# A change to a kernel

A Trainium2 kernel in Tile. Each change is traced through the code before it is run; then its result is given, and at the end why.

## The inputs

From the reference program:

~~~python
D_MODEL = 1024
BATCH = 1
SEQ = 256
DEPTH = 2
N_MIXERS = 2
N_POOL_LAYERS = (DEPTH + 1) // 2
N_MOBA_LAYERS = DEPTH // 2
POOL_WINDOWS = (2, 4, 8, 16)
N_POOL_GROUPS = len(POOL_WINDOWS)
POOL_GROUP = D_MODEL // N_POOL_GROUPS
HEAD_DIM = 64
N_HEADS = D_MODEL // HEAD_DIM
MOBA_BLOCK = 256
MOBA_TOPK = 3
Q_CHUNK = 128
NUM_BUCKETS = 32
MAX_DISTANCE = 1024
D_FF = 4 * D_MODEL
EPS = 1e-6
kernel_name = "hybrid_pool_moba_adaln_block"
_drawn_inputs = setup_inputs
def setup_inputs(seed: int = 0) -> dict:
    key = jax.random.key(seed)
    ks = jax.random.split(key, 16)
    f32 = jnp.float32
    D = D_MODEL
    nrm = lambda k, shape, s: jax.random.normal(k, shape, f32) * s
    return {
        "x": nrm(ks[0], (BATCH, SEQ, D), 1.0),
        "c": nrm(ks[1], (BATCH, D), 1.0),
        "rel_bias": nrm(ks[2], (NUM_BUCKETS, N_HEADS), 0.5),
        "w_mod": nrm(ks[3], (DEPTH, D, 6 * D), 0.5 * D ** -0.5),
        "b_mod": nrm(ks[4], (DEPTH, 6 * D), 0.02),
        "norm_mix": 1.0 + nrm(ks[5], (DEPTH, D), 0.02),
        "norm_mlp": 1.0 + nrm(ks[6], (DEPTH, D), 0.02),
        "w_pool": nrm(ks[7], (N_POOL_LAYERS, N_POOL_GROUPS, POOL_GROUP, POOL_GROUP), POOL_GROUP ** -0.5),
        "pool_scale": 1.0 + nrm(ks[8], (N_POOL_LAYERS, D), 0.05),
        "w_qkv": nrm(ks[9], (N_MOBA_LAYERS, D, 3 * D), D ** -0.5),
        "w_o": nrm(ks[10], (N_MOBA_LAYERS, D, D), D ** -0.5),
        "w_up": nrm(ks[11], (DEPTH, D, D_FF), D ** -0.5),
        "w_down": nrm(ks[12], (DEPTH, D_FF, D), D_FF ** -0.5),
        "norm_final": 1.0 + nrm(ks[13], (D,), 0.02),
    }
def setup_inputs(seed=0):
    import zlib
    import numpy as np
    out = dict(_drawn_inputs(seed))
    spreads = {}
    factors = {'norm_mix': 8.0,
     'norm_mlp': 4.482,
     'pool_scale': 4.186,
     'norm_final': 7.333,
     'rel_bias': 5.39}
    for name, (base, spread) in spreads.items():
        noise = np.random.default_rng([zlib.crc32(name.encode()), seed]).standard_normal(out[name].shape)
        drawn = base * np.exp(spread * noise) if base else spread * noise
        out[name] = __import__('jax').numpy.asarray(drawn.astype(out[name].dtype))
    for name, factor in factors.items():
        out[name] = (out[name] * factor).astype(out[name].dtype)
    return out
~~~

## The kernel

This version passes the check below.

~~~python
from collections import deque
from contextlib import ExitStack
import concourse.bass as bass
import concourse.tile as tile
from concourse import mybir
from concourse._compat import with_exitstack
F32 = mybir.dt.float32
F32R = mybir.dt.float32r
AF = mybir.ActivationFunctionType
ALU = mybir.AluOpType
AX = mybir.AxisListType
PSUM = bass.MemoryType.PSUM
P = 128
S = 256
D = 1024
KD = D // P
FF = 4 * D
KF = FF // P
H = 16
DH = 64
NP = H // 2
WINDOWS = (2, 4, 8, 16)
PAD = 8
EPS = 1e-6
NBUCKET = 32
REV = P - 1 + S
MASKED = -1e30
TPC = 16
HALF = TPC // 2
LO = S + 2
V_BMOD = 0
V_NMIX = V_BMOD + 2 * 6 * KD
V_NMLP = V_NMIX + 2 * KD
V_PSC = V_NMLP + 2 * KD
V_NF = V_PSC + KD
V_C = V_NF + KD
V_RC = V_C + KD
V_ID = V_RC + 4 * 16
V_PICK = V_ID + P
V_ALL = V_PICK + 32
GROUPS = (3, 2, 1, 0)
PAIRS = {f"sh{j}": ((0, 1, j), (0, 0, j)) for j in range(4)}
PAIRS |= {"g32": ((0, 2, 3), (0, 2, 2)), "g10": ((0, 2, 1), (0, 2, 0))}
PAIRS |= {f"mlp{j}": ((0, 4, j), (0, 3, j)) for j in range(1)}
PAIRS |= {f"shift{j}": ((0, 3, j),) for j in (1, 2)}
BY_VECTOR = {"g10", "shift1", "shift2"}
G_UP0, G_UP1, G_QKV, G_WO = 14, 4, 4, 5
def k_major_first(ns, kt, g):
    return [(n, k) for k in range(kt) for n in ns[:g]] + [(n, k) for n in ns[g:] for k in range(kt)]
UP_ORDER = [k_major_first(list(range(KF)), KD, g) for g in (G_UP0, G_UP1)]
DN_ORDER = k_major_first(list(range(KD)), KF, 0)
QKV_SEQ = [(0, 0), (0, 1)]
for _p in range(1, NP):
    QKV_SEQ += [(_p, 0), (_p, 1), (_p - 1, 2)]
QKV_SEQ += [(NP - 1, 2)]
QKV_ORDER = k_major_first([3 * p + j for p, j in QKV_SEQ], KD, G_QKV)
WO_ORDER = k_major_first(list(range(KD)), KD, G_WO)
UP_STEPS = KF * KD // HALF
DN_STEPS = UP_STEPS
QKV_STEPS = 3 * NP * KD // HALF
WO_STEPS = KD * KD // HALF
STEP_DN0 = UP_STEPS
STEP_QKV = STEP_DN0 + DN_STEPS
STEP_WO = STEP_QKV + QKV_STEPS
STEP_UP1 = STEP_WO + WO_STEPS
STEP_DN1 = STEP_UP1 + UP_STEPS
N_STEPS = STEP_DN1 + DN_STEPS
def spread(first, last, n):
    return [first + (last - first) * i // n for i in range(n)]
LATE_MODS = [(0, 5, 0), (1, 1, 0), (0, 5, 1), (1, 1, 1), (0, 5, 2), (1, 1, 2), (0, 5, 3), (1, 1, 3)]
LATE_MODS += [(1, m, j) for m in (0, 2, 4, 3, 5) for j in range(4)]
LATE_STEPS = (
    spread(17, STEP_DN0, 4)
    + spread(STEP_DN0, STEP_QKV - 2, 12)
    + spread(STEP_QKV + 7, STEP_WO - 1, 8)
    + spread(STEP_DN1 - 4, STEP_DN1 + 18, 4)
)
AHEAD = 3
PAIR_GAP = 8
N2_AT, N3_AT = 16, 18
RAW_BUFS = 5
HEAD_STEPS = 12
def load_order():
    order = []
    def pair(name):
        order.extend(("c", name, i) for i in range(2))
    for j in GROUPS:
        pair(f"sh{j}")
        order.append(("p", j))
    pair("g32")
    pair("g10")
    pair("mlp0")
    order.extend([("w0a",), ("w0b",), ("w", 1)])
    order.extend([("m", 0, 4, 1), ("c", "shift1", 0), ("w", 2), ("w", 3), ("m", 0, 4, 2), ("c", "shift2", 0)])
    order.extend([("w", 4), ("m", 0, 4, 3), ("m", 0, 3, 3), ("w", 5)])
    late = 0
    for h in range(HEAD_STEPS - AHEAD, N_STEPS):
        while late < len(LATE_STEPS) and LATE_STEPS[late] <= h:
            order.append(("m",) + LATE_MODS[late])
            late += 1
        if (h + AHEAD) % 2 == 0 and h + AHEAD < N_STEPS:
            order.append(("w", (h + AHEAD) // 2))
    return order
LOADS = load_order()
@with_exitstack
def tile_hybrid_pool_moba(
    ctx: ExitStack,
    tc: tile.TileContext,
    xT: bass.AP,
    c: bass.AP,
    small: bass.AP,
    rel_bias: bass.AP,
    w_mod: bass.AP,
    w_pool: bass.AP,
    w_all: bass.AP,
    onehot: bass.AP,
    out: bass.AP,
):
    nc = tc.nc
    const = ctx.enter_context(tc.tile_pool(name="const", bufs=1))
    raw_p = ctx.enter_context(tc.tile_pool(name="raw", bufs=RAW_BUFS))
    split_p = ctx.enter_context(tc.tile_pool(name="split", bufs=AHEAD + 1))
    xp = ctx.enter_context(tc.tile_pool(name="xp", bufs=1))
    act = ctx.enter_context(tc.tile_pool(name="act", bufs=1))
    tmp = ctx.enter_context(tc.tile_pool(name="tmp", bufs=2))
    dram = ctx.enter_context(tc.tile_pool(name="dram", bufs=1, space=bass.MemoryType.DRAM))
    ps = ctx.enter_context(tc.tile_pool(name="ps", bufs=8, space=PSUM))
    ctx.enter_context(tc.manual_schedule())
    def bank(name):
        return ps.tile([P, 512], F32, tag="ps", name=name)
    def al_tile(shape, name, dt=F32):
        return act.tile(shape, dt, tag="al", bufs=KF, name=name)
    def hl_tile(name):
        return act.tile([P, 2 * S + 4], F32R, tag="hl", bufs=KD, name=name)
    loaded = {}
    n_issued = [0]
    def raw_tile(name):
        return raw_p.tile([P, TPC * P], F32, tag="raw", name="raw_" + name)
    def issue():
        i = n_issued[0]
        if i == len(LOADS):
            return
        n_issued[0] += 1
        key = LOADS[i]
        half = HALF * P
        if key[0] == "p":
            t = al_tile([P, 4 * P], f"wp{key[1]}")
            nc.sync.dma_start(t, w_pool[0][:, key[1] * 4 * P : (key[1] + 1) * 4 * P])
        elif key[0] == "w0a":
            t = loaded["w", 0] = raw_tile("w_0")
            nc.sync.dma_start(t[:, :half], w_all[0][:, :half])
        elif key[0] == "w0b":
            t = loaded["w", 0]
            nc.sync.dma_start(t[:, half:], w_all[0][:, half:])
        else:
            if key[0] == "c":
                layer, m, j = PAIRS[key[1]][key[2]]
                src = w_mod[layer, m * 4 + j]
            else:
                src = w_mod[key[1], key[2] * 4 + key[3]] if key[0] == "m" else w_all[key[1]]
            t = raw_tile("_".join(str(a) for a in key))
            nc.sync.dma_start(t, src)
        loaded[key] = t
        if n_issued[0] < len(LOADS) and LOADS[n_issued[0]][0] in ("p", "w0b"):
            issue()
    vec = const.tile([P, V_ALL], F32, name="vec")
    nc.sync.dma_start(vec, small)
    x = xp.tile([P, KD, S], F32, name="x")
    xs = [x[:, k] for k in range(KD)]
    nc.scalar.dma_start(x, xT.rearrange("p (a b) -> p a b", a=KD))
    for _ in range(RAW_BUFS):
        issue()
    ident = vec[:, V_ID : V_ID + P]
    pick = vec[:, V_PICK : V_PICK + 32]
    rc = vec[:, V_RC : V_RC + 64].rearrange("p (a b) -> p a b", a=4)
    ones = const.tile([P, 1], F32, name="ones")
    nc.vector.memset(ones, 1.0)
    epsc = const.tile([P, 1], F32, name="epsc")
    nc.vector.memset(epsc, EPS)
    warm = const.tile([P, 1], F32, name="warm")
    nc.scalar.activation(warm, ones, AF.Silu)
    ccol = const.tile([P, KD], F32, name="ccol")
    nc.scalar.activation(ccol, vec[:, V_C : V_C + KD], AF.Silu)
    nc.scalar.activation(warm, ones, AF.Sqrt)
    cact = const.tile([P, D], F32, name="cact")
    rb = const.tile([NBUCKET, H], F32, name="rb")
    nc.gpsimd.dma_start(rb, rel_bias)
    oh = const.tile([NBUCKET, S], F32, name="oh")
    nc.gpsimd.dma_start(oh, onehot)
    brow = const.tile([H, REV], F32, name="brow")
    nc.gpsimd.memset(brow[:, : P - 1], MASKED)
    ready = deque()
    def split_hi(h, between=None):
        raw = loaded["w", h // 2][:, h % 2 * HALF * P : (h % 2 + 1) * HALF * P]
        hi = split_p.tile([P, HALF * P], F32R, tag="whi", name=f"w{h}_hi")
        if between is None:
            nc.scalar.copy(hi, raw)
        else:
            a = HALF // 2 * P
            nc.scalar.copy(hi[:, :a], raw[:, :a])
            between()
            nc.scalar.copy(hi[:, a:], raw[:, a:])
        return raw, hi
    def split_lo(h, raw, hi):
        lo = split_p.tile([P, HALF * P], F32R, tag="wlo", name=f"w{h}_lo")
        nc.vector.tensor_sub(lo, raw, hi.bitcast(F32))
        if h % 2 == 1:
            issue()
        ready.extend((hi[:, t * P : (t + 1) * P], lo[:, t * P : (t + 1) * P]) for t in range(HALF))
    def split(h):
        if h < N_STEPS:
            split_lo(h, *split_hi(h))
    def mm_wide(b, w, hl, start, stop):
        hi, lo = w
        nc.tensor.matmul(b, hi, hl[:, : 2 * S], start=start, stop=False)
        nc.tensor.matmul(b[:, S:], lo, hl[:, :S], start=False, stop=stop)
    def mm_sum(dst, w, xh, xl, start, stop):
        hi, lo = w
        nc.tensor.matmul(dst, hi, xh, start=start, stop=False)
        nc.tensor.matmul(dst[:, :S], hi, xl, start=False, stop=False)
        nc.tensor.matmul(dst, lo, xh, start=False, stop=stop)
    def mm_sums(todo):
        for i in range(3):
            for dst, w, xh, xl, start, stop in todo:
                nc.tensor.matmul(
                    dst, w[i // 2], xl if i == 1 else xh, start=start and i == 0, stop=stop and i == 2
                )
    mods = {(i, m): const.tile([P, KD], F32, name=f"mod{i}_{m}") for i in range(2) for m in range(6)}
    known = set()
    def mod_bias(layer, m, j):
        b0 = V_BMOD + (layer * 6 + m) * KD + 2 * j
        return vec[:, b0 : b0 + 2]
    def mod_dve(key, a):
        layer, m, j = key
        raw = loaded[("m",) + key].rearrange("p (a b) -> p a b", a=2)
        dst = mods[layer, m][:, 2 * j : 2 * j + 2]
        nc.vector.scalar_tensor_tensor(
            raw[:, a], raw[:, a], 1.0, cact, op0=ALU.mult, op1=ALU.mult, accum_out=dst[:, a : a + 1]
        )
        if a == 1:
            nc.vector.tensor_add(dst, dst, mod_bias(*key))
            known.add(key)
            issue()
    def pair_mm(name, i, region):
        whole = name in BY_VECTOR
        nk = KD if whole else KD // 2
        w = loaded["c", name, i].rearrange("p (k q n) -> p k q n", k=nk, q=4)
        cols = slice(0, 64) if whole else slice(0, P)
        for k in range(nk):
            c0 = k if whole else i * nk + k
            for q in range(4):
                nc.tensor.matmul(
                    region[32 * q : 32 * q + 32, cols], ccol[:, c0 : c0 + 1].to_broadcast([P, 32]), w[:, k, q],
                    start=c0 == 0, stop=c0 == KD - 1, skip_group_check=True,
                )
        issue()
    def pair_out(name, i, region):
        key = PAIRS[name][i]
        layer, m, j = key
        base = 0 if name in BY_VECTOR else 64 * i
        for a in range(2):
            t = tmp.tile([P, 32], F32, tag="pk", bufs=4, name="pk")
            nc.vector.scalar_tensor_tensor(
                t, region[:, base + a * 32 : base + (a + 1) * 32], mod_bias(*key)[:, a : a + 1], pick,
                op0=ALU.add, op1=ALU.mult, accum_out=mods[layer, m][:, 2 * j + a : 2 * j + a + 1],
            )
        known.add(key)
    def mod(*key):
        for a in range(2):
            mod_dve(key, a)
            yield
    junk = [bank("junk")]
    fill = act.tile([P, 2, S], F32, tag="T", bufs=NP, name="fill")[:, 0]
    nc.vector.memset(fill, 1.0)
    def keep_warm(n):
        for _ in range(n):
            nc.tensor.matmul(junk[0][:, :S], fill[:, :P], fill, start=True, stop=True)
    def weave(*streams):
        streams = list(streams)
        while streams:
            for g in list(streams):
                try:
                    next(g)
                except StopIteration:
                    streams.remove(g)
    def gain(layer, m, v0, g, j0=0, j1=KD):
        assert all((layer, m, j) in known for j in range(j0 // 2, j1 // 2))
        v = v0 + layer * KD
        nc.vector.scalar_tensor_tensor(
            g[:, j0:j1], mods[layer, m][:, j0:j1], 1.0, vec[:, v + j0 : v + j1], op0=ALU.add, op1=ALU.mult
        )
    def modv(layer, m, k=None):
        assert all((layer, m, j) in known for j in (range(4) if k is None else (k // 2,))), (layer, m)
        return mods[layer, m]
    class Rms:
        def __init__(self, name):
            self.name = name
            self.bank = None
            self.sq = {}
            self.acc = None
        def square(self, k):
            if k == 0:
                t = self.acc = xp.tile([P, S], F32, tag="ssq", bufs=1, name=f"{self.name}_acc")
            else:
                t = self.sq[k] = tmp.tile([P, S], F32, tag="sq", bufs=3, name=f"{self.name}_sq{k}")
            nc.scalar.activation(t, xs[k], AF.Square)
        def fold(self, k):
            if k > 0:
                nc.vector.tensor_add(self.acc, self.acc, self.sq.pop(k))
        def sums(self, sq, stop):
            first = self.bank is None
            if first:
                self.bank = bank(f"{self.name}_rms")
            for t in range(2):
                nc.tensor.matmul(
                    self.bank[:, t : t + 1], sq[:, t * P : (t + 1) * P], ones, start=first and t == 0, stop=stop,
                    skip_group_check=True,
                )
        def rstd(self):
            n = self.name
            s = tmp.tile([P, 2], F32, tag="s", name=f"{n}_s")
            nc.scalar.activation(s, self.bank[:, :2], AF.Sqrt, scale=1.0 / D, bias=epsc)
            v = tmp.tile([P, 2], F32, tag="v", name=f"{n}_v")
            nc.vector.tensor_scalar(v, self.bank[:, :2], -0.5 / D, -0.5 * EPS, op0=ALU.mult, op1=ALU.add)
            y = tmp.tile([P, 2], F32, tag="y", name=f"{n}_y")
            nc.vector.reciprocal(y, s)
            q = tmp.tile([P, 2], F32, tag="q", name=f"{n}_q")
            nc.vector.tensor_mul(q, y, y)
            nc.vector.tensor_mul(q, q, v)
            self.r = tmp.tile([P, 2], F32, tag="r", name=f"{n}_r")
            nc.vector.scalar_tensor_tensor(self.r, q, 1.5, y, op0=ALU.add, op1=ALU.mult)
        def spread(self):
            for t in range(2):
                nc.tensor.matmul(
                    self.bank[:, S + t * P : S + (t + 1) * P], self.r[:, t : t + 1].to_broadcast([P, P]), ident,
                    start=True, stop=True,
                )
            return self.bank[:, S : 2 * S]
        def to_sbuf(self):
            R = tmp.tile([P, S], F32, tag="R", bufs=2, name=f"{self.name}_R")
            nc.scalar.copy(R, self.bank[:, S : 2 * S])
            return R
    class WideRms:
        def __init__(self, name):
            self.name = name
            self.bank = None
        def sums(self, sq, stop):
            first = self.bank is None
            if first:
                self.bank = bank(f"{self.name}_rms")
            nc.tensor.matmul(self.bank[:, :S], fill[:, :P], sq, start=first, stop=stop)
        def rstd(self):
            n = self.name
            def row(part, tag="u", bufs=5):
                return tmp.tile([P, S], F32, tag=tag, bufs=bufs, name=f"{n}_{part}")
            total = self.bank[:, :S]
            s, v, y, q, R = row("s"), row("v"), row("y"), row("q"), row("R", "R", 2)
            nc.scalar.activation(s, total, AF.Sqrt, scale=1.0 / D, bias=epsc)
            nc.vector.tensor_scalar(v, total, -0.5 / D, -0.5 * EPS, op0=ALU.mult, op1=ALU.add)
            nc.vector.reciprocal(y, s)
            nc.vector.tensor_mul(q, y, y)
            nc.vector.tensor_mul(q, q, v)
            nc.vector.scalar_tensor_tensor(R, q, 1.5, y, op0=ALU.add, op1=ALU.mult)
            return R
    def scaled(k, R, name):
        t = al_tile([P, S], f"{name}_xr{k}")
        nc.vector.tensor_mul(t, xs[k], R)
        return t
    def unnormed(name, k, gs):
        t = hl_tile(f"{name}_raw{k}")
        nc.scalar.activation(t[:, :S], xs[k], AF.Copy, scale=gs[:, k : k + 1])
        nc.vector.scalar_tensor_tensor(
            t[:, LO : LO + S], xs[k], gs[:, k : k + 1], t[:, :S].bitcast(F32), op0=ALU.mult, op1=ALU.subtract
        )
        return t
    def shift_columns(t, k, sh):
        nc.scalar.copy(t[:, S : S + 1], sh[:, k : k + 1])
        nc.vector.tensor_sub(t[:, S + 1 : LO], sh[:, k : k + 1], t[:, S : S + 1].bitcast(F32))
    def unnormed_out(b, R, name):
        u = tmp.tile([P, S], F32, tag="u", bufs=5, name=f"{name}_u")
        nc.vector.tensor_mul(u, b[:, :S], R)
        e = tmp.tile([P, 1], F32, tag="b", bufs=4, name=f"{name}_b")
        nc.vector.tensor_reduce(e, b[:, S:LO], axis=AX.X, op=ALU.add)
        return u, e
    def residual(b, k, gate):
        t = tmp.tile([P, S], F32, tag="rt", name="rt")
        nc.scalar.activation(t, b[:, S:], AF.Copy, scale=gate[:, k : k + 1])
        nc.vector.tensor_add(t, t, xs[k])
        nc.vector.scalar_tensor_tensor(xs[k], b[:, :S], gate[:, k : k + 1], t, op0=ALU.mult, op1=ALU.add)
    def residual_sum(src, k, gate):
        nc.vector.scalar_tensor_tensor(xs[k], src, gate[:, k : k + 1], xs[k], op0=ALU.mult, op1=ALU.add)
    rms = Rms("n0")
    sq = [al_tile([P, 2, S], f"n0_sq{i}") for i in range(4)]
    keep_warm(13)
    for i in range(4):
        nc.scalar.activation(sq[i], x[:, 2 * i : 2 * i + 2], AF.Square)
    pms = [bank("pma"), bank("pmb")]
    region = {}
    for i, name in enumerate(["sh3", "sh2", "sh1", "sh0", "g32", ("g10", 0), ("g10", 1), "mlp0"]):
        region[name] = pms[i % 2][:, i // 2 * P : (i // 2 + 1) * P]
    nc.vector.tensor_add(sq[0], sq[0], sq[1])
    nc.vector.tensor_add(sq[2], sq[2], sq[3])
    pair_mm("sh3", 0, region["sh3"])
    for i in (0, 2):
        for a in range(2):
            rms.sums(sq[i][:, a], (i, a) == (2, 1))
    gs = const.tile([P, KD], F32, name="gs0_1")
    def pad_tile(name, clear):
        t = al_tile([P, 2, PAD + S], name)
        if clear:
            nc.gpsimd.memset(t[:, :, :PAD], 0.0)
        return t
    pads = [pad_tile(f"ph{g}", True) for g in range(4)]
    pd = [None] * 4
    def mixer(g):
        w = WINDOWS[g]
        gain(0, 1, V_NMIX, gs, 2 * g, 2 * g + 2)
        sh = mods[0, 0]
        h = pads[g]
        for a in range(2):
            k = 2 * g + a
            nc.scalar.activation(
                h[:, a, PAD:], xr[g][:, a], AF.Identity, bias=sh[:, k : k + 1], scale=gs[:, k : k + 1]
            )
        yield
        cur, step = h, 1
        while step < w:
            nxt = pad_tile(f"win{g}_{step}", 2 * step < w)
            nc.vector.tensor_add(nxt[:, :, PAD:], cur[:, :, PAD:], cur[:, :, PAD - step : PAD + S - step])
            yield
            cur, step = nxt, 2 * step
        pd[g] = al_tile([P, 2, S], f"pd{g}")
        nc.vector.scalar_tensor_tensor(
            pd[g], cur[:, :, PAD:], 1.0 / w, h[:, :, PAD:], op0=ALU.mult, op1=ALU.subtract
        )
        e = tmp.tile([P, 2, 16], F32, tag="pe", name=f"pe{g}")
        nc.vector.tensor_mul(
            e[:, :, : w - 1], cur[:, :, PAD : PAD + w - 1], rc[:, g : g + 1, : w - 1].to_broadcast([P, 2, w - 1])
        )
        nc.vector.tensor_sub(pd[g][:, :, : w - 1], e[:, :, : w - 1], h[:, :, PAD : PAD + w - 1])
    pools = {}
    def pool_products(g):
        b = pools[g] = bank(f"pool{g}")
        wp = loaded["p", g].rearrange("p (t n) -> p t n", t=4)
        for n in range(2):
            for k in range(2):
                nc.tensor.matmul(
                    b[:, n * S : (n + 1) * S], wp[:, 2 * n + k], pd[g][:, k], start=k == 0, stop=k == 1
                )
    g1 = const.tile([P, KD], F32, name="g1p")
    n1 = WideRms("n1")
    sq1 = {}
    def pool_out(g):
        cols = slice(2 * g, 2 * g + 2)
        nc.vector.tensor_mul(g1[:, cols], mods[0, 2][:, cols], vec[:, V_PSC + 2 * g : V_PSC + 2 * g + 2])
        for n in (1, 0):
            residual_sum(pools[g][:, n * S : (n + 1) * S], 2 * g + n, g1)
            sq1[2 * g + n] = al_tile([P, S], f"n1_sq{2 * g + n}")
            nc.scalar.activation(sq1[2 * g + n], xs[2 * g + n], AF.Square)
    def pool_sum(k):
        n1.sums(sq1[k], k == 0)
    def take(name, half):
        pair_mm(name, half, region.get((name, half)) or region[name])
    def given(name, i):
        pair_out(name, i, region.get((name, i)) or region[name])
    def both_given(name):
        for i in range(2):
            given(name, i)
    rms.rstd()
    take("sh3", 1)
    both_given("sh3")
    R = rms.spread().rearrange("p (a b) -> p a b", a=1).to_broadcast([P, 2, S])
    cb = [bank(f"cb{i}") for i in range(2)]
    for k in range(KD):
        i, a = divmod(k, KD // 2)
        nc.tensor.matmul(
            cb[i][:, a * P : (a + 1) * P], ccol[:, k : k + 1].to_broadcast([P, P]), ident, start=True, stop=True
        )
    xr = [None] * 4
    def normed(g):
        xr[g] = al_tile([P, 2, S], f"n0_xr{g}")
        nc.vector.tensor_mul(xr[g], x[:, 2 * g : 2 * g + 2], R)
    normed(3)
    m = [mixer(g) for g in range(4)]
    next(m[3])
    for g in (2, 1, 0):
        normed(g)
    for i in range(2):
        nc.scalar.copy(cact[:, i * D // 2 : (i + 1) * D // 2], cb[i])
    take("sh2", 0)
    keep_warm(3)
    take("sh2", 1)
    keep_warm(3)
    for _ in range(4):
        next(m[3])
    both_given("sh2")
    next(m[2])
    weave(m[3])
    take("sh1", 0)
    pool_products(3)
    take("sh1", 1)
    weave(m[2])
    both_given("sh1")
    next(m[1])
    pool_products(2)
    take("sh0", 0)
    keep_warm(2)
    take("sh0", 1)
    weave(m[1])
    both_given("sh0")
    next(m[0])
    pool_products(1)
    take("g32", 0)
    keep_warm(2)
    weave(m[0])
    take("g32", 1)
    pool_products(0)
    both_given("g32")
    pool_out(3)
    pool_out(2)
    take("g10", 0)
    for k in (7, 6, 5):
        pool_sum(k)
    given("g10", 0)
    pool_out(1)
    take("g10", 1)
    pool_sum(4)
    given("g10", 1)
    pool_out(0)
    pool_sum(3)
    pool_sum(2)
    take("mlp0", 0)
    pool_sum(1)
    pool_sum(0)
    R1 = n1.rstd()
    keep_warm(1)
    take("mlp0", 1)
    gs01 = const.tile([P, KD], F32, name="gs0_4")
    given("mlp0", 0)
    gain(0, 4, V_NMLP, gs01, 0, 2)
    junk[0] = bank("junk2")
    keep_warm(2)
    hl = [None] * KD
    class Input:
        def __init__(self, j):
            self.ks = (2 * j, 2 * j + 1)
            self.u = {}
        def gain(self):
            gain(0, 4, V_NMLP, gs01, self.ks[0], self.ks[1] + 1)
        def scaled(self, R, a=None):
            for k in self.ks if a is None else self.ks[a : a + 1]:
                self.u[k] = tmp.tile([P, S], F32, tag="h", bufs=2, name=f"h01_u{k}")
                nc.vector.scalar_tensor_tensor(self.u[k], xs[k], gs01[:, k : k + 1], R, op0=ALU.mult, op1=ALU.mult)
        def high(self, a=None):
            sh = modv(0, 3, self.ks[0])
            for k in self.ks if a is None else self.ks[a : a + 1]:
                hl[k] = hl_tile(f"h01_{k}")
                nc.scalar.activation(hl[k][:, :S], self.u[k], AF.Identity, bias=sh[:, k : k + 1])
        def low(self, k):
            nc.vector.scalar_tensor_tensor(
                hl[k][:, S : 2 * S], self.u[k], modv(0, 3, k)[:, k : k + 1], hl[k][:, :S].bitcast(F32),
                op0=ALU.add, op1=ALU.subtract,
            )
        def all(self, R):
            self.gain()
            self.scaled(R)
            self.high()
            for k in self.ks:
                self.low(k)
    now = [0]
    due = {}
    late = [0]
    def later(d, fn):
        due.setdefault(now[0] + d, []).append(fn)
    def late_mods(h):
        while late[0] < 2 * len(LATE_STEPS) and LATE_STEPS[late[0] // 2] + late[0] % 2 <= h:
            mod_dve(LATE_MODS[late[0] // 2], late[0] % 2)
            late[0] += 1
    def next_tile():
        t = now[0]
        todo = due.pop(t, [])
        while todo:
            for fn in todo:
                fn()
            todo = due.pop(t, [])
        if t % HALF == 0:
            h = t // HALF
            if h >= HEAD_STEPS - AHEAD:
                late_mods(h)
                split(h + AHEAD)
        now[0] += 1
        return ready.popleft()
    def up(layer, hl, R):
        name = f"m{layer}u"
        g = (G_UP0, G_UP1)[layer]
        al = [None] * KF
        banks = {}
        first_tiles = []
        def done(n):
            nm = f"{name}{n}"
            def join():
                b = None
                if R is None:
                    u = tmp.tile([P, S], F32, tag="u", bufs=5, name=f"{nm}_u")
                    nc.scalar.activation(u, banks[n][:, :S], AF.Relu)
                else:
                    u, b = unnormed_out(banks[n], R[0], nm)
                later(1, lambda: square(u, b))
            def square(u, b):
                if R is not None:
                    nc.scalar.activation(u, u, AF.Relu, bias=b)
                if n < g:
                    nc.vector.tensor_mul(u, u, u)
                else:
                    nc.scalar.activation(u, u, AF.Square)
                high(n, u)
            def join_pair():
                u = act.tile([P, 2, S], F32, tag="T", bufs=NP, name=f"{nm}_u")
                nc.scalar.activation(u, banks[n].rearrange("p (a b) -> p a b", a=2), AF.Relu)
                later(1, lambda: square_pair(u))
            def square_pair(u):
                nc.vector.tensor_mul(u, u, u)
                later(3, lambda: high(n - 1, u[:, 0]))
                later(7, lambda: high(n, u[:, 1]))
            def high(n, u):
                t = al_tile([P, 2 * S], f"{name}{n}_al", F32R)
                nc.scalar.copy(t[:, :S], u)
                later(HALF - 1, lambda: low(n, u, t))
            def low(n, u, t):
                nc.vector.tensor_sub(t[:, S:], u, t[:, :S].bitcast(F32))
                al[n] = t
            if n >= g:
                later(0, join)
            elif R is not None:
                later(HALF * n, join)
            elif n % 2 == 1:
                later(PAIR_GAP * (n // 2), join_pair)
        for n, k in UP_ORDER[layer]:
            w = next_tile()
            paired = R is None and n < g and n % 2 == 1
            if k == 0:
                banks[n] = banks[n - 1] if paired else bank(f"{name}{n}")
            t = hl[k]
            if R is None:
                a = S if paired else 0
                last = n % 2 == 1 or n >= g
                args = (banks[n][:, a : a + S], w, t[:, :S], t[:, S : 2 * S], k == 0 and a == 0, k == KD - 1 and last)
                if k == 0 and n < HALF:
                    first_tiles.append(args)
                    if n == HALF - 1:
                        mm_sums(first_tiles)
                else:
                    mm_sum(*args)
            else:
                mm_sum(banks[n][:, :LO], w, t[:, :LO], t[:, LO : LO + S], k == 0, k == KD - 1)
            if k == KD - 1:
                done(n)
        return al
    def matmul_out(banks, n, k, w, t, last_k, wide):
        if wide and n < KD - 1:
            mm_wide(banks[n], w, t, k == 0, k == last_k)
        else:
            mm_sum(banks[n][:, :S], w, t[:, :S], t[:, S:], k == 0, k == last_k)
    def tile_out(banks, n, gate, rms, after, wide, wait=0):
        if n < KD - 1:
            def res():
                if wide:
                    residual(banks[n], n, gate())
                else:
                    residual_sum(banks[n][:, :S], n, gate())
                later(2, lambda: (rms.square(n), after(n)))
                later(4, lambda: rms.fold(n))
            later(wait, res)
        else:
            residual_sum(banks[n][:, :S], n, gate())
            after(n)
            rms.square(n)
    def down(layer, al, rms, after):
        name = f"m{layer}d"
        banks = {}
        for n, k in DN_ORDER:
            w = next_tile()
            if k == 0:
                banks[n] = bank(f"{name}{n}")
            matmul_out(banks, n, k, w, al[k], KF - 1, True)
            if k == KF - 1:
                tile_out(banks, n, lambda n=n: modv(layer, 5, n), rms, after, True)
    def norm_tail(rms, R, at):
        later(at, lambda: (rms.sums(rms.acc, False), rms.sums(rms.sq.pop(KD - 1), True)))
        later(at + 1, rms.rstd)
        def keep():
            rms.spread()
            R[0] = rms.to_sbuf()
        later(at + 10, keep)
    def head(d, *fns):
        def run():
            for fn in fns:
                fn()
        later(d, run)
    def mods_of(m, j):
        return lambda: weave(mod(0, m, j))
    def splits(*hs):
        return lambda: [split(h) for h in hs]
    def take_late(name, half):
        def run():
            if name not in region:
                region[name] = bank("pmc")[:, :P]
            take(name, half)
        return run
    def inputs(j):
        return lambda: Input(j).all(R1)
    first = Input(0)
    first.scaled(R1, 0)
    given("mlp0", 1)
    first.scaled(R1, 1)
    w0 = split_hi(0, lambda: first.high(0))
    first.high(1)
    first.low(0)
    split_lo(0, *w0)
    first.low(1)
    split(1)
    head(2, splits(2))
    head(6, splits(3))
    head(7, mods_of(4, 1))
    head(14, take_late("shift1", 0), lambda: given("shift1", 0), inputs(1))
    head(18, splits(4))
    head(24, splits(5))
    head(28, splits(6))
    head(33, splits(7))
    head(36, mods_of(4, 2))
    head(43, take_late("shift2", 0), lambda: given("shift2", 0), inputs(2))
    head(44, splits(8))
    head(49, splits(9), mods_of(4, 3))
    head(57, mods_of(3, 3), splits(10), inputs(3))
    head(66, splits(11))
    T = []
    def bias_row():
        pb = bank("pb")
        nc.tensor.matmul(pb[:H, :S], rb, oh, start=True, stop=True)
        nc.vector.tensor_copy(brow[:, P - 1 :], pb[:H, :S])
        bd = dram.tile([H, REV], F32, name="bd")
        nc.gpsimd.dma_start(bd, brow)
        def window(p):
            t = act.tile([P, 2, S], F32, tag="T", bufs=NP, name=f"T{p}")
            nc.sync.dma_start(
                t, bass.AP(tensor=bd.tensor, offset=bd.offset + 2 * p * REV, ap=[[1, P], [REV, 2], [1, S]])
            )
            T.append(t)
        for p in range(NP):
            later(8 + 12 * p, lambda p=p: window(p))
    later(225, bias_row)
    al = up(0, hl, None)
    raws = [None] * KD
    gs10 = const.tile([P, KD], F32, name="gs1_1")
    def before_qkv(n):
        if n % 2 == 0:
            gain(1, 1, V_NMIX, gs10, n, n + 2)
        raws[n] = unnormed("h10", n, gs10)
        for k in range(n if n > KD - 3 else 0 if n == KD - 3 else KD, n + 1):
            shift_columns(raws[k], k, modv(1, 0))
    rms = Rms("n2")
    down(0, al, rms, before_qkv)
    R = [None]
    norm_tail(rms, R, N2_AT)
    class Pair:
        def __init__(self, p):
            self.p = p
            self.qk = None
            self.mx, self.sm, self.rs, self.PT, self.v = {}, {}, {}, {}, None
        def dst(self, j):
            p = self.p
            if self.qk is None:
                self.qk = al_tile([P, 2, S], f"qk{p}")
            if j == 2:
                self.vT = tmp.tile([P, S], F32, tag="vT", name=f"vT{p}")
                return self.vT[:, ::-1]
            return self.qk[:, 0] if j == 0 else self.qk[:, 1, ::-1]
        def done(self, j, b):
            u, e = unnormed_out(b, R[0], f"qkv{self.p}_{j}")
            later(1, lambda: nc.scalar.activation(self.dst(j), u, AF.Identity, bias=e))
            if j == 1:
                later(10, self.scores)
            if j == 2:
                later(9, self.values)
        def scores(self):
            p = self.p
            self.sc = [bank(f"sc{p}_{e}") for e in range(2)]
            for t in range(2):
                n = (t + 1) * P
                for e in range(2):
                    rows = slice(e * DH, (e + 1) * DH)
                    nc.tensor.matmul(
                        self.sc[e][:, t * P : t * P + n], self.qk[rows, 0, t * P : (t + 1) * P],
                        self.qk[rows, 1, S - n :], start=True, stop=True,
                    )
            self.prob = [al_tile([P, 2, (t + 1) * P], f"L{p}_{t}") for t in range(2)]
            for i, (t, e) in enumerate(((0, 0), (0, 1), (1, 0), (1, 1))):
                later(2 + i, lambda t=t, e=e: self.logits(t, e))
                later(10 + i, lambda t=t, e=e: self.exp(t, e))
                later(16 + i, lambda t=t, e=e: self.normalize(t, e))
            later(25, lambda: self.transposes(0))
            later(26, lambda: self.transposes(1))
        def logits(self, t, e):
            n = (t + 1) * P
            L = self.prob[t]
            nc.vector.scalar_tensor_tensor(
                L[:, e], self.sc[e][:, t * P : t * P + n], DH**-0.5, T[self.p][:, e, :n], op0=ALU.mult, op1=ALU.add
            )
            if e == 1:
                self.mx[t] = tmp.tile([P, 2], F32, tag="mx", bufs=4, name=f"mx{self.p}_{t}")
                nc.vector.tensor_reduce(self.mx[t], L, axis=AX.X, op=ALU.max, negate=True)
        def exp(self, t, e):
            L = self.prob[t]
            if e == 0:
                self.sm[t] = tmp.tile([P, 2], F32, tag="sm", bufs=4, name=f"sm{self.p}_{t}")
            nc.scalar.activation(
                L[:, e], L[:, e], AF.Exp, bias=self.mx[t][:, e : e + 1], accum_out=self.sm[t][:, e : e + 1]
            )
            if e == 1:
                self.rs[t] = tmp.tile([P, 2], F32, tag="rs", bufs=4, name=f"rs{self.p}_{t}")
                nc.vector.reciprocal(self.rs[t], self.sm[t])
            if self.p == NP - 1 and t + e == 2:
                nc.scalar.activation(warm, ones, AF.Sqrt)
        def normalize(self, t, e):
            L = self.prob[t][:, e]
            nc.scalar.activation(L, L, AF.Copy, scale=self.rs[t][:, e : e + 1])
        def transposes(self, e):
            p = self.p
            pt = bank(f"pt{p}_{e}")
            for i, src in enumerate((self.prob[0][:, e, :], self.prob[1][:, e, P:], self.prob[1][:, e, :P])):
                nc.tensor.transpose(pt[:, i * P : (i + 1) * P], src, ident)
            PT = al_tile([P, 3 * P], f"PT{p}_{e}")
            later(1, lambda: nc.scalar.copy(PT, pt[:, : 3 * P]))
            self.PT[e] = PT
            self.have()
        def values(self):
            p = self.p
            pv = bank(f"pv{p}")
            for t in range(2):
                nc.tensor.transpose(pv[:, t * P : (t + 1) * P], self.vT[:, t * P : (t + 1) * P], ident)
            self.v = tmp.tile([P, 2, P], F32, tag="v2", name=f"v{p}")
            later(1, lambda: nc.scalar.copy(self.v.rearrange("p a b -> p (a b)"), pv[:, :S]))
            self.have()
        def have(self):
            if self.v is not None and len(self.PT) == 2:
                later(9 if self.p < NP - 1 else 5, self.outputs)
        def outputs(self):
            p = self.p
            po = bank(f"po{p}")
            for e in range(2):
                cols = slice(e * DH, (e + 1) * DH)
                nc.tensor.matmul(po[cols, :S], self.v[:, 1, cols], self.PT[e][:, :S], start=True, stop=False)
                nc.tensor.matmul(po[cols, P:S], self.v[:, 0, cols], self.PT[e][:, S:], start=False, stop=True)
            def split_o():
                o = al_tile([P, 2 * S], f"ol{p}", F32R)
                nc.scalar.copy(o[:, :S], po[:, :S])
                def low():
                    nc.vector.tensor_sub(o[:, S:], po[:, :S], o[:, :S].bitcast(F32))
                    ol[p] = o
                later(1, low)
            later(2, split_o)
    ol = [None] * NP
    pairs = [Pair(p) for p in range(NP)]
    banks = {}
    for i, (n, k) in enumerate(QKV_ORDER):
        w = next_tile()
        p, j = divmod(n, 3)
        if k == 0:
            banks[n] = bank(f"qkv{p}_{j}")
        t = raws[k]
        mm_sum(banks[n][:, :LO], w, t[:, :LO], t[:, LO : LO + S], k == 0, k == KD - 1)
        if k == KD - 1:
            later(4 * (i % G_QKV) if i < G_QKV * KD else 0, lambda p=p, j=j, b=banks[n]: pairs[p].done(j, b))
    raws = [None] * KD
    gs11 = const.tile([P, KD], F32, name="gs1_4")
    def before_mlp1(n):
        if n == 0:
            gain(1, 4, V_NMLP, gs11)
        raws[n] = unnormed("h11", n, gs11)
        shift_columns(raws[n], n, modv(1, 3))
    rms = Rms("n3")
    banks = {}
    for n, k in WO_ORDER:
        w = next_tile()
        if k == 0:
            banks[n] = bank(f"wo{n}")
        matmul_out(banks, n, k, w, ol[k], KD - 1, False)
        if k == KD - 1:
            tile_out(banks, n, lambda: modv(1, 2), rms, before_mlp1, False, 3 * n if n < G_WO else 0)
    R = [None]
    norm_tail(rms, R, N3_AT)
    al = up(1, raws, R)
    rms = Rms("nf")
    zs = [act.tile([P, 2, S], F32, tag="T", bufs=NP, name=f"z{i}") for i in range(KD // 2)]
    def gained(k):
        nc.scalar.activation(
            zs[k // 2][:, k % 2], xs[k], AF.Copy, scale=vec[:, V_NF + k : V_NF + k + 1]
        )
    down(1, al, rms, lambda n: gained(n) if n < KD - 1 else None)
    zT = [[bank(f"zT{t}_{i}") for i in range(2)] for t in range(2)]
    def turned(k):
        for t in range(2):
            a = k % 4 * P
            nc.tensor.transpose(zT[t][k // 4][:, a : a + P], zs[k // 2][:, k % 2, t * P : (t + 1) * P], ident)
    rms.sums(rms.acc, False)
    for k in range(KD // 2):
        turned(k)
    rms.sums(rms.sq.pop(KD - 1), True)
    gained(KD - 1)
    for k in range(KD // 2, KD):
        turned(k)
    rms.rstd()
    for i in range(2):
        for t in range(2):
            y = al_tile([P, D // 2], f"y{t}_{i}")
            r = rms.r[:, t : t + 1]
            if t == 0:
                nc.vector.tensor_scalar_mul(y, zT[t][i], r)
            else:
                nc.scalar.activation(y, zT[t][i], AF.Copy, scale=r)
            nc.sync.dma_start(out[t * P : (t + 1) * P, i * D // 2 : (i + 1) * D // 2], y)
def kernel(x, c, rel_bias, w_mod, b_mod, norm_mix, norm_mlp, w_pool, pool_scale,
           w_qkv, w_o, w_up, w_down, norm_final):
    import numpy as np
    import concourse.bacc as bacc
    from concourse.bass_utils import run_bass_kernel_spmd
    asf = lambda a: np.ascontiguousarray(np.asarray(a))
    def cols(v):
        v = asf(v).reshape(-1, P)
        return v.T
    def chunks(t):
        n = t.shape[0] // TPC
        return asf(t.reshape(n, TPC, P, P).transpose(0, 2, 1, 3).reshape(n, P, TPC * P))
    def tiles(w):
        kt, nt = w.shape[0] // P, w.shape[1] // P
        return w.reshape(kt, P, nt, P).transpose(2, 0, 1, 3)
    x, w_mod, w_pool, w_qkv, w_o, w_up, w_down = (
        asf(a) for a in (x, w_mod, w_pool, w_qkv, w_o, w_up, w_down)
    )
    by_row = w_mod.transpose(0, 2, 1).reshape(2, 24, 2, P, D).transpose(0, 1, 3, 2, 4).reshape(2, 24, P, 2 * D)
    wm = asf(by_row)
    for name, keys in PAIRS.items():
        both = np.concatenate([w_mod[i][:, m * D + 2 * j * P : m * D + 2 * (j + 1) * P] for i, m, j in keys], axis=1)
        if name in BY_VECTOR:
            both = both.reshape(KD, P, -1, 2, 4, 32).transpose(2, 1, 0, 4, 3, 5).reshape(-1, P, 2 * D)
        else:
            both = both.reshape(2, KD // 2, P, 4, 4, 32).transpose(0, 2, 1, 4, 3, 5).reshape(2, P, 2 * D)
        for half, (i, m, j) in enumerate(keys):
            wm[i, 4 * m + j] = both[half]
    wp = np.concatenate([tiles(w_pool[0, g]).reshape(-1, P, P) for g in range(4)])
    def ordered(w, order):
        t = tiles(w)
        return chunks(np.stack([t[n, k] for n, k in order]))
    wqkv = w_qkv[0].reshape(D, 3, NP, P).transpose(0, 2, 1, 3).reshape(D, 3 * D)
    w_all = np.concatenate(
        [ordered(w_up[0], UP_ORDER[0]), ordered(w_down[0], DN_ORDER), ordered(wqkv, QKV_ORDER),
         ordered(w_o[0], WO_ORDER), ordered(w_up[1], UP_ORDER[1]), ordered(w_down[1], DN_ORDER)]
    )
    dist = np.arange(S)
    edges = [int(np.ceil(2.0 ** (4 + 3 * j / 8) - 1e-9)) for j in range(16)]
    bucket = np.array([d if d < 16 else 15 + sum(d >= e for e in edges) for d in dist])
    onehot = (bucket[None, :] == np.arange(NBUCKET)[:, None]).astype(np.float32)
    rcount = np.zeros((P, 4, 16), np.float32)
    for g, w in enumerate(WINDOWS):
        rcount[:, g, :] = 1.0 / np.minimum(np.arange(16) + 1, w).astype(np.float32)
    small = np.concatenate(
        [cols(b_mod), cols(norm_mix), cols(norm_mlp), cols(pool_scale), cols(norm_final), cols(c),
         rcount.reshape(P, 64), np.eye(P, dtype=np.float32),
         np.tile(np.eye(32, dtype=np.float32), (4, 1))],
        axis=1,
    )
    arrays = {
        "xT": asf(x[0].T.reshape(KD, P, S).transpose(1, 0, 2).reshape(P, KD * S)),
        "c": asf(c),
        "small": asf(small),
        "rel_bias": asf(rel_bias),
        "w_mod": wm,
        "w_pool": chunks(wp),
        "w_all": w_all,
        "onehot": onehot,
    }
    nc = bacc.Bacc("TRN2", target_bir_lowering=False, num_devices=1)
    args = [
        nc.dram_tensor(f"in_{n}", a.shape, mybir.dt.from_np(a.dtype), kind="ExternalInput").ap()
        for n, a in arrays.items()
    ]
    o = nc.dram_tensor("out_0", (S, D), F32, kind="ExternalOutput").ap()
    with tile.TileContext(nc) as tc:
        tile_hybrid_pool_moba(tc, *args, o)
    r = run_bass_kernel_spmd(nc, [{f"in_{n}": a for n, a in arrays.items()}], core_ids=[0])
    got = r.results[0]["out_0"]
    return asf(got.reshape(1, S, D))
~~~

## The check

Each version is built for the chip and then run in the instruction-level simulator with its race detector on. The run must end, and the outputs must be finite and agree with the reference within bounds. A version can fail by a data race, a semaphore race, a deadlock, NaN or inf, wrong values, a read of memory that it has not written, or a refusal by the build. The simulator fills memory that was never written with NaN and refuses most reads of bytes that still belong to an earlier tile. Tile gives a tile its slot at its first write; tiles of one tag take their slots in the order in which the code first writes them, while other ready work may be reordered; a deadlock over slots is found when the kernel is built. The race detector takes semaphore waits and drains, with what follows from them, as order. Queue order serves between TensorE's matmuls and transposes, except in the row-tile case below; on another engine it does not order a compute instruction's write after an earlier compute instruction's read, whatever the distance. It also counts as data races, when nothing orders them, two engines on one PSUM bank and 32-partition quadrant, reads included; two matmuls from different row tiles of one tiling mode into one bank and quadrant; and two Pool instructions in which different Q7 cores both read or both write the same 16 partitions, the cores being counted from each operand's start partition. A wait on an engine's compute instruction covers its earlier compute instructions. Most reads of SBUF or PSUM bytes last written under another tensor's name are refused, padding included.

## Change 1, to the kernel above

~~~diff
--- before.py
+++ after.py
@@ -254,11 +254,11 @@
                     start=c0 == 0, stop=c0 == KD - 1, skip_group_check=True,
                 )
         issue()
-    def pair_out(name, i, region):
+    def pair_out(name, i, region, tiles=(0, 1)):
         key = PAIRS[name][i]
         layer, m, j = key
         base = 0 if name in BY_VECTOR else 64 * i
-        for a in range(2):
+        for a in tiles:
             t = tmp.tile([P, 32], F32, tag="pk", bufs=4, name="pk")
             nc.vector.scalar_tensor_tensor(
                 t, region[:, base + a * 32 : base + (a + 1) * 32], mod_bias(*key)[:, a : a + 1], pick,
@@ -316,12 +316,15 @@
                     self.bank[:, t : t + 1], sq[:, t * P : (t + 1) * P], ones, start=first and t == 0, stop=stop,
                     skip_group_check=True,
                 )
+        def total(self):
+            return self.bank[:, :2]
         def rstd(self):
             n = self.name
+            total = self.total()
             s = tmp.tile([P, 2], F32, tag="s", name=f"{n}_s")
-            nc.scalar.activation(s, self.bank[:, :2], AF.Sqrt, scale=1.0 / D, bias=epsc)
+            nc.scalar.activation(s, total, AF.Sqrt, scale=1.0 / D, bias=epsc)
             v = tmp.tile([P, 2], F32, tag="v", name=f"{n}_v")
-            nc.vector.tensor_scalar(v, self.bank[:, :2], -0.5 / D, -0.5 * EPS, op0=ALU.mult, op1=ALU.add)
+            nc.vector.tensor_scalar(v, total, -0.5 / D, -0.5 * EPS, op0=ALU.mult, op1=ALU.add)
             y = tmp.tile([P, 2], F32, tag="y", name=f"{n}_y")
             nc.vector.reciprocal(y, s)
             q = tmp.tile([P, 2], F32, tag="q", name=f"{n}_q")
@@ -337,31 +340,24 @@
                 )
             return self.bank[:, S : 2 * S]
         def to_sbuf(self):
-            R = tmp.tile([P, S], F32, tag="R", bufs=2, name=f"{self.name}_R")
+            R = tmp.tile([P, S], F32, tag="R", name=f"{self.name}_R")
             nc.scalar.copy(R, self.bank[:, S : 2 * S])
             return R
-    class WideRms:
-        def __init__(self, name):
-            self.name = name
-            self.bank = None
+    class WideRms(Rms):
         def sums(self, sq, stop):
             first = self.bank is None
             if first:
                 self.bank = bank(f"{self.name}_rms")
             nc.tensor.matmul(self.bank[:, :S], fill[:, :P], sq, start=first, stop=stop)
-        def rstd(self):
-            n = self.name
-            def row(part, tag="u", bufs=5):
-                return tmp.tile([P, S], F32, tag=tag, bufs=bufs, name=f"{n}_{part}")
-            total = self.bank[:, :S]
-            s, v, y, q, R = row("s"), row("v"), row("y"), row("q"), row("R", "R", 2)
-            nc.scalar.activation(s, total, AF.Sqrt, scale=1.0 / D, bias=epsc)
-            nc.vector.tensor_scalar(v, total, -0.5 / D, -0.5 * EPS, op0=ALU.mult, op1=ALU.add)
-            nc.vector.reciprocal(y, s)
-            nc.vector.tensor_mul(q, y, y)
-            nc.vector.tensor_mul(q, q, v)
-            nc.vector.scalar_tensor_tensor(R, q, 1.5, y, op0=ALU.add, op1=ALU.mult)
-            return R
+        def total(self):
+            own = tmp.tile([P, 2], F32, tag="own", name=f"{self.name}_own")
+            for t in range(2):
+                d = tmp.tile([P, S], F32, tag="sq", bufs=3, name=f"{self.name}_d{t}")
+                nc.vector.scalar_tensor_tensor(
+                    d[:, :P], self.bank[:, t * P : (t + 1) * P], 1.0, ident, op0=ALU.mult, op1=ALU.mult,
+                    accum_out=own[:, t : t + 1],
+                )
+            return own
     def scaled(k, R, name):
         t = al_tile([P, S], f"{name}_xr{k}")
         nc.vector.tensor_mul(t, xs[k], R)
@@ -461,8 +457,8 @@
         n1.sums(sq1[k], k == 0)
     def take(name, half):
         pair_mm(name, half, region.get((name, half)) or region[name])
-    def given(name, i):
-        pair_out(name, i, region.get((name, i)) or region[name])
+    def given(name, i, tiles=(0, 1)):
+        pair_out(name, i, region.get((name, i)) or region[name], tiles)
     def both_given(name):
         for i in range(2):
             given(name, i)
@@ -524,20 +520,19 @@
     given("g10", 0)
     pool_out(1)
     take("g10", 1)
-    pool_sum(4)
     given("g10", 1)
     pool_out(0)
+    pool_sum(4)
     pool_sum(3)
     pool_sum(2)
-    take("mlp0", 0)
     pool_sum(1)
     pool_sum(0)
-    R1 = n1.rstd()
+    take("mlp0", 0)
+    n1.rstd()
     keep_warm(1)
     take("mlp0", 1)
+    R1 = n1.spread()
     gs01 = const.tile([P, KD], F32, name="gs0_4")
-    given("mlp0", 0)
-    gain(0, 4, V_NMLP, gs01, 0, 2)
     junk[0] = bank("junk2")
     keep_warm(2)
     hl = [None] * KD
@@ -710,9 +705,11 @@
     def inputs(j):
         return lambda: Input(j).all(R1)
     first = Input(0)
-    first.scaled(R1, 0)
-    given("mlp0", 1)
-    first.scaled(R1, 1)
+    for a in range(2):
+        given("mlp0", 0, (a,))
+        given("mlp0", 1, (a,))
+        gain(0, 4, V_NMLP, gs01, a, a + 1)
+        first.scaled(R1, a)
     w0 = split_hi(0, lambda: first.high(0))
     first.high(1)
     first.low(0)
~~~

### Trace

1. The diff in order.
 - `pair_out`/`given`: new `tiles` argument choosing which column halves of a pair are emitted; tag "pk" (4 slots), columns of `mods`.
 - `Rms.total`: returns `self.bank[:, :2]`; `rstd` reads through it. `to_sbuf`: drops `bufs=2` on tag "R".
 - `WideRms`: becomes a subclass of `Rms`; its 256-wide `rstd` (tags "u" and "R") goes; `total` takes a diagonal through tag "sq" into a [128, 2] tile "own".
 - `pool_sum(4)` moves after `pool_out(0)`, `take("mlp0", 0)` after the sums; `R1 = n1.spread()` replaces the SBUF row; `given("mlp0", 0)` and its `gain` move down.
 - First input: a loop over a emits given, given, gain, scaled per column.

2. `pair_out` with `tiles=(a,)`. Column a of mods (0,4) and (0,3) is written by `accum_out=mods[layer, m][:, 2*j+a : ...]`. On a=0, `gain(0, 4, V_NMLP, gs01, 0, 1)` reads column 0 of mods[0,4], written two calls earlier. Its assert ranges over `range(0, 0)` and is empty; on a=1 it covers j=0, already in `known`. `first.high(0)` asks `modv(0, 3, 0)`, also known. `first.scaled(R1, a)` reads gs01 column a, just written. `gs01` exists before the loop.

3. `WideRms` values. `fill[:, :P]` is all ones, so each partition of `bank[:, :S]` holds the full column totals. Multiplying columns t*128..t*128+127 by `ident` and summing leaves, on partition p, the total for token t*128+p. The inherited `rstd` then makes r [128, 2] with the same scale 1/D. `spread` multiplies a broadcast r column by `ident`, so column q of the result holds r[q] on every partition, which is the row wanted. `Rms.__init__` supplies `self.bank = None`, and `sums` allocates it.

4. Operands of the new instructions. The diagonal reads one PSUM tensor and one SBUF tensor; the skill's PSUM page says VectorE may take at most one tensor input from PSUM, and this has one. `scaled` reads xs (SBUF), R1 (PSUM) and a scalar in SBUF: one PSUM tensor again. Tag "sq" with 3 slots and [P, S] shape matches its other users, and only `d[:, :P]` is written and never read afterwards.

5. `spread` on the n1 bank. Its `start=True` clears the written bits of the whole bank, as the PSUM page states, but not data; the sums group is already closed by `pool_sum(0)` and nothing later accumulates there. The matmul needs `self.r`, hence comes after the vector and scalar reads of `bank[:, :S]`.

6. Moved pool sums. `n1.sums(sq1[k], k == 0)` runs in order 7, 6, 5, 4, 3, 2, 1, 0, so start falls on k=7 and stop on k=0 as before. `sq1[4]` is written by `pool_out(2)`, long before. `pool_out(1)` and `pool_out(0)` are both written before their squares are read.

7. Lifetime of the n1 bank. Before, `R1` was an SBUF tile with tag "R", and the bank was finished once `rstd` read it. Now `R1` is `self.bank[:, S:2*S]`, and it is read by `inputs(j)`, which runs `Input(j).all(R1)` at heads 14, 43 and 57. So the bank stays in use until `inputs(3)` at t=57. Does the 8-slot "ps" tag have room until then?

8. Banks held in `up(0, hl, None)`. `G_UP0 = 14`, and `UP_ORDER[0]` begins k-major over n=0..13. `paired` puts n odd into n-1's bank, so seven banks: m0u0, m0u2, ..., m0u12. Tiles t=0..7 are issued together at t=7 by `mm_sums`; t=8, 10, 12 open the remaining three. By t=13 all seven are written. They accumulate until k=7, that is t from 98 on, and are read only after that, in `join_pair`. None can be released earlier.
 With the n1 bank that is 7 + 1 = 8 slots, all full. pma, pmb and junk2 have had their last accesses by then and can be reused.

9. Next first write in the tag: head 14, `take_late("shift1", 0)`, does `region[name] = bank("pmc")[:, :P]` and then `pair_mm`, a ninth live bank. It must have a slot before its first matmul. In the old version 7 + 1 (pmc) = 8 fitted exactly. Now pmc needs the n1 bank released, which needs the `scaled` reads of `inputs(1)`, `inputs(2)` and `inputs(3)` done.

10. Could those reads be moved ahead of pmc by reordering? `scaled` itself needs `gain` from mods (0,4,j), which come by `mod_dve` and not through pmc. But its output is `tmp.tile([P, S], F32, tag="h", bufs=2, ...)`. `inputs(1)` fills both "h" slots with u2 and u3. Those are released after `high` and `low`, which read `modv(0, 3, ...)` columns 2 and 3. These come from `given("shift1", 0)`, with PAIRS "shift1" = (0,3,1), which reads the pmc bank. So u4 to u7 cannot be written until pmc has been written.
 The cycle is: pmc waits for the n1 bank; the n1 bank waits for u4..u7; those wait for the "h" slots; the slots wait for shift1; shift1 waits for pmc. No order of ready work opens it. The seven up banks offer no escape either: their k=2 tiles need `hl[2]`, made by `inputs(1)`.

11. Remaining places. `to_sbuf` without `bufs` takes the pool's 2, unchanged. `own` and the small "s", "v", "y", "q", "r" tiles have the default 2 slots, with n0's users done. Removing the wide rows from "u" shrinks demand only.

12. Weighing. Arithmetic, operands, written bits and column order of the rewritten norm hold. The one fault is the PSUM budget: R1 kept in its bank until t=57 makes nine live banks at t=14 against `bufs=8`, with a true dependency cycle behind it. It is certain on every schedule, and a deadlock over slots is found at the build, so nothing else should be met before it. The forecast is a deadlock.

Verdict before the run: it deadlocks (chance of passing: 4 in 100).

### Result

The version deadlocked.

~~~text
DeadlockException: Deadlock detected!
Tile pmc_786 (needed by I-787, InstMatmult from kernel.py::252) is waiting for a slot of tag 'ps' of pool 'ps' (bufs=8); all of that tag's slots are held by m0u0_722, m0u10_772, m0u12_779, m0u2_727, m0u4_728, m0u6_735, m0u8_765, n1_rms_567.
Tile raw_w_4_819 (needed by I-820, InstDMACopy from kernel.py::162) is waiting for a slot of tag 'raw' of pool 'raw' (bufs=5); all of that tag's slots are held by raw_c_shift1_0_648, raw_c_shift2_0_739, raw_m_0_4_2_733, raw_w_2_683, raw_w_3_720.
If the tiles on a line above must be live at the same time, raise bufs= for their tag or give some of them another tag.
[cut]
~~~

## Trying a fix

Steps 7 to 10 found it: `pmc_786` waits on tag 'ps' (bufs=8), held by seven `m0u` banks and `n1_rms_567`; the 'raw' line follows. `R1` needs an SBUF copy for later inputs, before `up`; the first input can still read PSUM.

~~~diff
--- before.py
+++ after.py
@@ -716,4 +716,5 @@
     split_lo(0, *w0)
     first.low(1)
+    R1 = n1.to_sbuf()
     split(1)
     head(2, splits(2))
~~~

`inputs(j)` looks up `R1` when it runs, so heads 14, 43 and 57 read the SBUF row. The n1 bank ends at the copy, leaving seven up banks plus pmc in 8 slots. Tag "R" keeps its 2 slots, used by n1, n2 and n3, and the n1 row ends at t=57, before the n3 row. The remaining risk is SBUF space: `own` adds a small tag to a tight total, though a count gives a fit. A hidden later fault seems unlikely. Chance of passing: 90 in 100.

The patched version passed the check.

The run confirms that the build, race detector and values pass with the SBUF row; the patched version was not run on a chip. The patch cures the fault. The narrow norm and the first input's PSUM read stay; the three deferred inputs give up theirs, at the price of one ScalarE copy and an "R" slot held until head 57.

## Why change 1 failed

The rule is the code's own `bufs=8` on tag `ps`: a bank counts as live until the last access that the program makes of it, deferred reads included, and no schedule can free a slot whose last reader needs the tile that is waiting for that slot. Before the change, `rstd` of `WideRms` returned an SBUF row, so the n1 bank was finished before `up` opened its banks, and `pmc` took the eighth slot.

On a chip. The build stops while the instructions are being ordered, so no program exists and nothing reaches a chip.

The trace in hindsight. Steps 7 to 10 decided it and hold: the bank count is what the build ran into, and copying the row out of the bank was enough to pass.

Step 5 is false in one place: "the vector and scalar reads of `bank[:, :S]`". In the changed version only the two vector `scalar_tensor_tensor` instructions in `total` read that range; the scalar Sqrt reads the SBUF tile `own`. The order claimed there still follows, since `self.r` depends on `own`.

The trace did not count the `raw` tag that the message also lists. The patched version leaves that tag alone and passes, so it needed no cure of its own.

To carry over. When a change makes a value that deferred code reads live in a PSUM bank instead of SBUF, count the banks live up to its last deferred read against the tag's bufs, and check whether freeing it depends on a tile that waits for a slot.
